# A change to a kernel

A Trainium2 kernel in Tile. Each change is traced through the code before it is run; then its result is given, and at the end why.

## The inputs

From the reference program:

~~~python
D_MODEL = 1024
BATCH = 1
SEQ = 512
DEPTH = 1
CHUNK = 64
D_MIX = D_MODEL
GROUP_W = D_MIX // 4
EPS = 1e-6
SB_HEADS = 4
SB_HEAD_DIM = GROUP_W // SB_HEADS
SB_BLOCK = 128
RG_WIDTH = GROUP_W
RG_BLOCKS = 4
RG_BLOCK_DIM = RG_WIDTH // RG_BLOCKS
RG_CONV = 4
RG_C = 8.0
HG_HEADS = 4
HG_DK = GROUP_W // HG_HEADS
HG_DV = GROUP_W // HG_HEADS
M2_HEADS = 4
M2_HEAD_DIM = GROUP_W // M2_HEADS
M2_GROUPS = 2
M2_STATE = 128
M2_CONV = 4
M2_CONV_DIM = GROUP_W + 2 * M2_GROUPS * M2_STATE
N_EXPERTS = 32
TOP_K = 4
D_FF = D_MODEL
SWIGLU_LIMIT = 7.0
SWIGLU_ALPHA = 1.702
MOE_BLOCK = 128
IN_WIDTHS = ([GROUP_W] * 3
             + [GROUP_W] * 2
             + [GROUP_W] * 4
             + [GROUP_W, M2_CONV_DIM, M2_HEADS])
D_IN = sum(IN_WIDTHS)
kernel_name = "hybrid_sb_rglru_hgrn2_ssd_moe"
_first_inputs = setup_inputs
_narrow_inputs = setup_inputs
~~~

The reference program's inputs, by name, type and shape:

~~~text
x: float32 [1, 512, 1024]
norm_mix_g: float32 [1, 1024]
w_in: float32 [1, 1024, 3332]
sb_norm_g: float32 [1, 256]
rg_conv_w: float32 [1, 4, 256]
rg_conv_b: float32 [1, 256]
rg_wa: float32 [1, 4, 64, 64]
rg_ba: float32 [1, 256]
rg_wx: float32 [1, 4, 64, 64]
rg_bx: float32 [1, 256]
rg_lambda: float32 [1, 256]
rg_norm_g: float32 [1, 256]
hg_lower_bounds: float32 [1, 256]
hg_norm_g: float32 [1, 256]
m2_conv_w: float32 [1, 4, 768]
m2_conv_b: float32 [1, 768]
m2_dt_bias: float32 [1, 4]
m2_a_log: float32 [1, 4]
m2_d: float32 [1, 4]
m2_norm_g: float32 [1, 256]
w_out: float32 [1, 1024, 1024]
norm_ffn_g: float32 [1, 1024]
router_w: float32 [1, 1024, 32]
router_b: float32 [1, 32]
moe_w_gu: float32 [1, 32, 1024, 2048]
moe_b_gu: float32 [1, 32, 2048]
moe_w_down: float32 [1, 32, 1024, 1024]
moe_b_down: float32 [1, 32, 1024]
final_norm_g: float32 [1024]
~~~

## The kernel

This version passes the check below. Parts that the changes do not touch are left out, as marked.

~~~python
import concourse.bass as bass
import concourse.tile as tile
from concourse import mybir
from concourse.bass import ds
from concourse.masks import make_identity
from concourse._compat import with_exitstack
from contextlib import ExitStack
import concourse._compat as _compat
def _quiet(msg, *args, **kwargs):
    pass
_compat.warn_once_per_call_stack = _quiet
try:
# ... lines 13 to 16 left out
FR = mybir.dt.float32r
# ... lines 18 to 21 left out
OP = mybir.AluOpType
PSUM = bass.MemoryType.PSUM
T, D, KD, NT = 512, 1024, 8, 4
EPS = 1e-6
T4, T2, S2 = 16, 6, 4
LAG = 5
AH1 = 2
K1 = 7
# ... lines 30 to 44 stand in the diff
SEQ, BIG = "LL" + 4 * "HLHLL" + 5 * "HL", 2
NSP = 3
FIN = "aaqqrAQrASQrAQrSSS"
def moe_consts(tc, a, keep, ra, early, ident, gcol, bgu, bd):
    nc = tc.nc
    cw = early[:, 0:512]
# ... lines 51 to 53 left out
    it = ra.tile([128, T], I32, name="it_i")
    nc.gpsimd.iota(it, pattern=[[1, T]], base=0, channel_multiplier=0)
    iota = c["iota"] = keep.tile([128, T], F32, name="iota")
# ... lines 57 to 65 left out
    nc.vector.scalar_tensor_tensor(pc[:, 4:5], pc[:, 4:5], 131072.0, pc[:, 3:4], op0=OP.mult, op1=OP.subtract)
    krow = c["krow"] = cw[:, 0:32]
    nc.vector.tensor_scalar(krow, iota[:, 0:32], -2.0, 0.0, op0=OP.add, op1=OP.min)
    nc.vector.scalar_tensor_tensor(krow, krow, 131072.0, iota[:, 0:32], op0=OP.mult, op1=OP.subtract)
# ... lines 70 to 73 left out
    of = c["onef"] = cw[:, 96:224]
    nc.gpsimd.memset(of, 1.0)
    tris = ra.tile([128, 128], F32, name="tris")
    nc.gpsimd.affine_select(tris, of, pattern=[[1, 128]], compare_op=OP.is_gt, fill=0.0, base=0, channel_multiplier=-1)
# ... lines 78 to 80 left out
    nc.gpsimd.tensor_copy(c["tri3"], tris[0:32, None, 0:32].to_broadcast([32, 3, 32]))
    c["rb"] = cw[:, 384:416]
    nc.sync.dma_start(c["rb"], a["router_b"].to_broadcast([128, NE]))
    c["gB"] = ra.tile([128, D], F32, name="gB")
    nc.sync.dma_start(c["gB"], a["norm_ffn_g"].to_broadcast([128, D]))
    c["rw"] = ra.tile([128, KD, NE], F32, name="rw")
    nc.sync.dma_start(c["rw"], a["router_w"][0].rearrange("(k p) e -> p k e", p=128))
    nc.gpsimd.tensor_tensor(c["rw"], c["rw"], gcol[:, :, None].to_broadcast([128, KD, NE]), op=OP.mult)
# ... lines 89 to 91 left out
    for r, n in enumerate(HCAP):
# ... lines 93 to 95 left out
    nc.gpsimd.tensor_copy(mv[:, :, :, 0], pc[:, 0:1, None].to_broadcast([128, NT, NTB]))
# ... lines 97 to 99 left out
def moe_biases(tc, a, bp, st, r_):
    nc = tc.nc
    bgu = bp.tile([96, 2048], BF, name="bgu")
    bd = bp.tile([96, D], FR, tag="yS", name="bd")
    r_["b"] = bgu, bd
    bst = [st[0:96, 0:1024], st[0:96, 1024:2048]]
    def load(f):
        src = a["moe_b_down"][0] if f == 2 else a["moe_b_gu"][0, :, 1024 * f:1024 * f + 1024]
        for s in range(3):
            nc.gpsimd.dma_start(bst[f % 2][32 * s:32 * s + 32, :], src)
    load(0)
    load(1)
    yield
    for f in range(2):
        cols = slice(1024 * f, 1024 * f + 1024)
        b = bst[f]
        nc.scalar.activation(bgu[:, cols], b, AF.Copy)
        nc.vector.tensor_tensor(b, b, bgu[:, cols], op=OP.subtract)
        yield
        nc.scalar.activation(bgu[32:64, cols], b[32:64, :], AF.Copy)
        nc.scalar.activation(bgu[64:96, cols], b[64:96, :], AF.Copy)
        nc.vector.tensor_tensor(b[64:96, :], b[64:96, :], bgu[64:96, cols], op=OP.subtract)
        yield
        nc.scalar.activation(bgu[64:96, cols], b[64:96, :], AF.Copy)
        if f == 0:
            load(2)
    yield
    nc.scalar.activation(bd, bst[0], AF.Copy)
    nc.vector.tensor_tensor(bd[64:96, :], bst[0][64:96, :], bd[64:96, :].bitcast(F32), op=OP.subtract)
    yield
def moe_chunk(nc, ring, a, reg, q, parts=1):
    w = ring.tile([128, 2048], F32, name="wch")
# ... lines 132 to 141 left out
def light_bias(nc, hp, c, sel):
    hh = hp.tile([128, 1024], F32, name="h")
    h = [hh[64 * (q % 2):64 * (q % 2) + 64, 512 * (q // 2):512 * (q // 2) + 512] for q in range(4)]
    for q in range(4):
# ... lines 146 to 158 stand in the diff
        s.order = []
        for j in range(NE + 1):
            s.order += [(j, q) for q in range(8)] if j < NE else []
            s.order += [(j - 1, q) for q in range(8, 12)] if j else []
    def upto(s, n):
        while len(s.got) < min(n, 12 * NE):
            j, q = s.order[len(s.got)]
            if j not in s.reg:
                s.reg[j] = j if j < 2 else s.nc.sync.value_load(s.rt.ordi[0:1, s.rank[j]:s.rank[j] + 1], min_val=0, max_val=NE - 1)
            s.got[j, q] = moe_chunk(s.nc, s.slots, s.a, s.reg[j], q, 2 if (j, q) == (NE - 1, 11) else 1)
    def before(s, j):
        s.upto(12 * j + 8)
    def of(s, j):
        return lambda q: s.got[j, q]
class Router:
# ... lines 174 to 181 stand in the diff
        r.ordo = tb.tile([1, 33], I32, name="ordo")
        r.eps = tb.tile([128, 1], F32, name="eps_m")
        r.nc.gpsimd.memset(r.eps, EPS)
        rt = tb
        r.ssq = rt.tile([128, NT], F32, name="ssq2")
        r.rtm = rt.tile([128, NT], F32, name="rtm")
# ... lines 188 to 194 stand in the diff
        r.mx = c["max"]
        r.mi = c["maxi"]
        r.mf = rt.tile([128, NT, 4], F32, name="mf")
        r.oh = early[:, 1024:1536].rearrange("p (i e x) -> p i e x", e=NE, x=4)
        r.ge = c["ge"]
        r.gs = rt.tile([128, NT], F32, name="gs")
        r.pm = r.lg
    def bank(r):
        return r.mp.tile([128, 512], F32, name="m")
    def rstd_a(r, o, i_, scale):
        r.nc.scalar.activation(o, i_, AF.Ln, bias=r.eps, scale=scale)
        r.nc.scalar.activation(o, o, AF.Exp, scale=-0.5)
    def rstd_b(r, o, i_, scale, tmp, eng=None):
        e = eng or r.nc.vector
        e.tensor_scalar(i_, i_, scale, EPS, op0=OP.mult, op1=OP.add)
# ... lines 210 to 212 left out
        e.tensor_tensor(o, o, tmp, op=OP.mult)
    def tile(r, i, banks=None):
        nc, c = r.nc, r.c
        h = r.acc[:, i, :]
# ... lines 217 to 223 stand in the diff
                nc.tensor.transpose(ps_[b][:, 128 * k:128 * k + 128], h[:, 512 * b + 128 * k:512 * b + 128 * k + 128], c["ident"])
        for b in range(2):
            o = hT[:, 4 * b:4 * b + 4, :].rearrange("p k n -> p (k n)")
            if b and i > 2:
                nc.vector.tensor_copy(o, ps_[b])
# ... lines 229 to 235 stand in the diff
            nc.tensor.matmul(pl[:, 0:NE], hT[:, k, :], c["rw"][:, k, :], start=k == 0, stop=k == KD - 1)
        r.rstd_a(ri, r.ssq[:, i:i + 1], 1.0 / D)
        r.rstd_b(ri, r.ssq[:, i:i + 1], 1.0 / D, r.rtm[:, i:i + 1])
        yield
        lg = r.lg[:, i, :]
        nc.vector.scalar_tensor_tensor(lg, pl[:, 0:NE], ri, c["rb"], op0=OP.mult, op1=OP.add)
# ... lines 242 to 244 left out
        nc.vector.tensor_tensor(r.oh[:, i], r.mf[:, i, None, :].to_broadcast([128, NE, 4]),
                                c["iota"][:, 0:NE, None].to_broadcast([128, NE, 4]), op=OP.is_equal)
        nc.vector.tensor_reduce(r.msk[:, i, :], r.oh[:, i], axis=mybir.AxisListType.X, op=OP.add)
        nc.vector.tensor_copy(r.mskb[:, i], r.msk[:, i, None, :].to_broadcast([128, 3, NE]))
        yield
        pq = ps_[1][:, 0:NE]
# ... lines 251 to 282 stand in the diff
        nc = r.nc
# ... lines 284 to 292 stand in the diff
        x0 = r.wk.tile([128, 1024], F32, tag="yL", name="x0")
        xp = r.wk.tile([128, KD, 128], F32, name="xp")
        for b in range(2):
            o = x0[:, 512 * b:512 * b + 512]
            if b:
                nc.vector.tensor_copy(o, r.p0[b])
            else:
                nc.scalar.activation(o, r.p0[b], AF.Copy)
        for b in range(2):
            p = r.p0[b]
# ... lines 303 to 307 left out
            else:
                nc.scalar.activation(o, p, AF.Copy)
        return xp
    def tables(r):
        nc, c, rt = r.nc, r.c, r.tb
# ... lines 313 to 323 left out
        sc = r.sc = rt.tile([96, 8], F32, name="sc")
        cnt, kc, rank = (sc[:, i:i + 1] for i in range(3))
        r.wt = r.wk.tile([128, 1024], FR, tag="aH", name="wt")
# ... lines 327 to 334 left out
        pmT = r.pmT = r.wk.tile([128, 1024], F32, tag="yH", name="pmT")[0:32, 0:T]
        nc.scalar.activation(pmT, pt[0:32, :], AF.Copy)
# ... lines 337 to 346 left out
    def more(r):
        nc, c, rt = r.nc, r.c, r.tb
        pc, iota, pk, PM, sc = c["pc"], c["iota"], r.pk, r.PM, r.sc
        cnt, kc, rank, cap, ov, nb, st, t0 = (sc[:, i:i + 1] for i in range(8))
        nc.vector.tensor_tensor(r.ge, r.mx[:, :, 0:4], r.mx[:, :, 0:1].to_broadcast([128, NT, 4]), op=OP.subtract)
# ... lines 352 to 354 left out
        nc.vector.tensor_tensor(r.ge, r.ge, r.gs[:, :, None].to_broadcast([128, NT, 4]), op=OP.mult)
        nc.vector.tensor_tensor(r.oh, r.oh, r.ge[:, :, None, :].to_broadcast([128, NT, NE, 4]), op=OP.mult)
# ... lines 357 to 361 left out
        nc.vector.tensor_tensor(r.gm[:, :, 1, :], gm, r.gm[:, :, 0, :].bitcast(F32), op=OP.subtract)
# ... lines 363 to 367 left out
        nc.vector.tensor_tensor(ov, cnt, cap, op=OP.subtract)
        nbt = rt.tile([96, 4], F32, name="nbt")
# ... lines 370 to 377 left out
        nc.vector.tensor_scalar(bm, iota[0:96, 0:32], st, None, op0=OP.subtract)
# ... lines 379 to 392 left out
        gmT = r.gmT = r.wk.tile([128, 1024], FR, tag="yL", name="gmT")[0:96, 0:T]
# ... lines 394 to 397 left out
        nc.scalar.activation(gmT, pg[0:96, :], AF.Copy)
# ... lines 399 to 405 left out
        for x in range(3, 6):
            nc.vector.tensor_copy(mv[:, :, :, x], gp)
            if x < 5:
                nc.vector.tensor_tensor(gp, gp, mv[:, :, :, x], op=OP.subtract)
# ... lines 410 to 412 left out
        nc.vector.tensor_tensor(r.posP[:, :, 32:64], p[:, 0:128].rearrange("p (i r) -> p i r", r=32),
                                ob[:, None, :].to_broadcast([128, NT, 32]), op=OP.subtract)
        yield
    def bdown(r):
        nc = r.nc
        for i in range(NT):
# ... lines 419 to 421 left out
                                 start=True, stop=True)
            for dh in range(2):
                o = r.acc[:, i, 512 * dh:512 * dh + 512]
# ... lines 425 to 431 stand in the diff
    ps = {"m": mp}
    def bank():
        return ps["m"].tile([128, 512], F32, name="m")
    def pair():
# ... lines 436 to 442 stand in the diff
            u.kind, u.col, u.n, u.base, u.halves, u.S = kind, col, n, base, False, None
            u.rep = {"H": 1, "L": 2, "B": 4}[kind]
            u.m = n * u.rep
            u.c, Unit.made = Unit.made, Unit.made + 1
            if col is not None:
                u.pos, u.mv, u.sel = posP[:, :, col:col + 1], mv[:, :, col, :], PMb[:, col:col + 1]
    H, L = list(range(1, NHV)), list(range(NHV, NE))
# ... lines 450 to 458 left out
    loads.rt, loads.rank = rt, [us[0].col for us in seq]
    seq[-1][0].halves = True
    for e in range(2):
        seq[e][0].sel = rt.sel0[:, e:e + 1]
    groups, rest = [], []
    for j, us in enumerate(seq):
# ... lines 465 to 476 left out
    tg = wk.tile([128, Unit.made + 1, 2], F32, name="tg")
    ix = wk.tile([128, len(groups) + 1], I32, name="ix")
    nc.gpsimd.memset(ix, 0)
    def onehot(u):
        u.G = wk.tile([128, NT, 128], BF, name="G", bufs=2)
        s = [128, NT, u.rep, u.n]
        nc.vector.tensor_tensor(u.G[:, :, 0:u.m].rearrange("p i (x n) -> p i x n", x=u.rep), u.pos[:, :, :, None].to_broadcast(s),
                                iota[:, None, None, u.base:u.base + u.n].to_broadcast(s), op=OP.is_equal)
# ... lines 485 to 491 left out
    def fetch(g):
# ... lines 493 to 496 left out
        rows = wk.tile([128, D], F32, name="rows", bufs=2)
        nc.gpsimd.indirect_dma_start(rows[0:m, :], None, rt.xd[:, :], bass.IndirectOffsetOnAxis(ap=ix[0:m, g:g + 1], axis=0),
                                     bounds_check=T - 1, oob_is_err=False)
        return rows, m
    def turn(g, rows, m, banks):
        u = groups[g][0][0]
        if u.kind == "H":
            xx = early.tile([128, 2, KD, 128], FR, tag="xx", name="xx")
# ... lines 505 to 513 left out
        for b in range(2):
            p = banks[b][:, 0:4 * m].rearrange("p (k n) -> p k n", n=m)
            if u.kind == "H":
                nc.scalar.activation(u.xH[:, 4 * b:4 * b + 4, :], p, AF.Copy)
            elif b:
                nc.vector.tensor_copy(xp[:, 4:8, 0:m], p)
            else:
                nc.scalar.activation(xp[:, 0:4, 0:m], p, AF.Copy)
        if u.kind == "H":
            for b in range(2):
                p = banks[b][:, 0:4 * m].rearrange("p (k n) -> p k n", n=m)
# ... lines 525 to 537 stand in the diff
                s.made.append((wh, wl))
                n -= 1
        def take(s):
            s.used += 1
            if len(s.made) < s.used:
                s.used -= 1
                s.make((10 ** 6, 0), 1)
                s.used += 1
            return s.made[s.used - 1]
    def three(ps_, xh, xl, wh, wl, start, stop):
        for z, (x, w) in enumerate(((xh, wh), (xh, wl), (xl, wh))):
            for q in range(2):
                nc.tensor.matmul(ps_[q], x, w[:, 512 * q:512 * q + 512], start=start and z == 0, stop=stop and z == 2)
    def bias(u, hh):
# ... lines 552 to 561 left out
        for q in range(4):
            nc.tensor.matmul(u.h[q], u.sel.to_broadcast([96, n]), c["bgu"][:, 512 * q:512 * q + 512], start=True, stop=False)
    def gemm1(us, chunk, k, splits, limit):
        W = chunk(k)
        last = k == KD - 1
        for u in us:
            if u.kind == "H":
                for half in range(2):
                    wh, wl = splits.take()
                    three(u.h[2 * half:2 * half + 2], u.xH[:, k, :], u.xL[:, k, :], wh, wl, False, last)
                    splits.make(limit)
# ... lines 573 to 577 left out
    def act(us):
        for u in us:
            u.av = wk.tile([128, 256], F32, name="avB") if u.kind == "B" else wk.tile([128, 1024], F32, name="av")
            do = []
            for o, hv in u.views:
                m, n = hv.shape[0], hv.shape[1] // 2
                g = s2p.tile([128, 512], F32, tag="s2", name="ag")[0:m, 0:n]
# ... lines 585 to 591 left out
    def back(us):
        for u in us:
            if u.kind == "B":
# ... lines 595 to 597 left out
                u.aT = s2p.tile([128, 512], F32, tag="s2", name="aT")[:, 0:256].rearrange("p (j q n) -> p j q n", j=2, q=4)
                nc.scalar.activation(u.aT.rearrange("p j q n -> p (j q n)"), p[:, 0:256], AF.Copy)
# ... lines 600 to 602 left out
            for b, p in enumerate(ps_):
# ... lines 604 to 606 left out
            if u.kind == "H":
                aH = wk.tile([128, KD, 128], FR, name="aH")
                aL = wk.tile([128, KD, 128], FR, name="aL")
                u.aH, u.aL = aH[:, :, 0:m], aL[:, :, 0:m]
                pv = [p[:, 0:4 * m].rearrange("p (k n) -> p k n", n=m) for p in ps_]
                for b in range(2):
                    nc.scalar.activation(u.aH[:, 4 * b:4 * b + 4, :], pv[b], AF.Copy)
                for b in range(2):
                    nc.vector.tensor_tensor(u.aL[:, 4 * b:4 * b + 4, :], pv[b], u.aH[:, 4 * b:4 * b + 4, :].bitcast(F32), op=OP.subtract)
            else:
                u.aT = wk.tile([128, 4, 2, 64], F32, name="aTL")
                nc.scalar.activation(u.aT.rearrange("p k g n -> p (k g n)"), ps_[0], AF.Copy)
    def gemm2(us, chunk, f, splits, limit):
        for u in us:
            if f == (1 if u.kind == "B" else 0):
                u.y = [pair()[:, 0:512]] if u.kind == "B" else [bank()[0:u.m, :] for _ in range(2 if u.kind == "H" else 1)]
            if u.kind == "H":
                wh, wl = splits.take()
                three(u.y, u.aH[:, f, :], u.aL[:, f, :], wh, wl, f == 0, f == KD - 1)
                splits.make(limit)
            elif u.kind == "B":
                if f % 2:
                    for j in range(2):
                        W = down_tile(chunk, f - 1 + j)
# ... lines 631 to 634 left out
            else:
                W = down_tile(chunk, f)
# ... lines 637 to 640 left out
    def yout(us):
        for u in us[::-1]:
            if u.kind == "H":
                n = u.n
                u.yH = wk.tile([128, 2, 512], FR, name="yH")[0:n]
                u.yL = wk.tile([128, 2, 512], FR, name="yL")[0:n]
                for j in range(2):
                    nc.scalar.activation(u.yH[:, j, :], u.y[j], AF.Copy, scale=u.gate[0:n, :])
                for j in range(2):
                    nc.vector.scalar_tensor_tensor(u.yL[:, j, :], u.y[j], u.gate[0:n, :], u.yH[:, j, :].bitcast(F32), op0=OP.mult, op1=OP.subtract)
                continue
            ny[0] += 1
            u.yS = (bp if ny[0] % 2 else wk).tile([128, 2, 512], FR, tag="yS", name="yS")
            y = u.y[0]
            if u.halves:
                nc.scalar.activation(u.yS[:, 0, :], y, AF.Copy, scale=u.gate)
                nc.vector.scalar_tensor_tensor(u.yS[:, 1, :], y, u.gate, u.yS[:, 0, :].bitcast(F32), op0=OP.mult, op1=OP.subtract)
# ... lines 658 to 662 left out
            for dh, s_, o_ in parts:
                nc.scalar.activation(u.yS[s_, dh, :], y[s_, :], AF.Copy, scale=u.gate[s_, :])
            for dh, s_, o_ in parts:
                nc.vector.scalar_tensor_tensor(u.yS[o_, dh, :], y[s_, :], u.gate[s_, :], u.yS[s_, dh, :].bitcast(F32), op0=OP.mult, op1=OP.subtract)
    def hot(us):
        for u in us:
            if u.S is None:
                u.S = wk.tile([128, T], FR, name="S", bufs=3)[0:u.m]
                nc.vector.tensor_scalar(u.S, iota[0:u.m, :], u.tok[0:u.m, :], None, op0=OP.is_equal)
    def add(us, i, cols=slice(0, D)):
        hh = pair()
        for dh in range(2):
# ... lines 675 to 677 left out
            for u in us:
# ... lines 679 to 681 left out
                elif u.halves:
                    r_ = slice(64 * dh, 64 * dh + 64)
                    todo += [(Si[r_, :], u.yS[r_, 0, :]), (Si[r_, :], u.yS[r_, 1, :])]
                else:
                    todo.append((Si, u.yS[:, dh, :]))
            for z, (s, y) in enumerate(todo):
                nc.tensor.matmul(hh[:, 512 * dh:512 * dh + 512], s, y, start=z == 0, stop=z == len(todo) - 1)
        o = acc[:, i, cols]
        nc.vector.tensor_tensor(o, o, hh[:, cols], op=OP.add)
    splits = Splits([loads.of(j) for j, us in enumerate(seq) if us[0].kind == "H"])
    heavy = [j for j, us in enumerate(seq) if us[0].kind == "H"]
    where = {}
    for g, us in enumerate(groups):
# ... lines 695 to 701 left out
    def prepare():
# ... lines 703 to 705 left out
        if g not in hots:
            for u, _ in groups[g]:
                onehot(u)
            hots.add(g)
        elif g < 2 or g - 2 in turned:
            for u, _ in groups[g]:
# ... lines 712 to 721 left out
    def steps(*gens):
        for g in gens:
            yield from g
    def run(g, n=1000):
        for _ in range(n):
            if next(g, "end") == "end":
                return
    loads.before(1)
    xp = rt.places0()
    for e in range(2):
        seq[e][0].xT = xp[:, :, 64 * e:64 * e + 64]
    first = steps(rt.tables(), rt.more())
# ... lines 734 to 736 left out
            yield
            ids(seq[e][0])
            yield
    pending = []
# ... lines 741 to 746 stand in the diff
            ps["m"] = ctx.enter_context(tc.tile_pool(name="m2", bufs=2, space=PSUM, side="right"))
        if j >= 1:
            loads.before(j + 1)
        if j == 0:
            u.views, u.h = [(0, rt.h0[0])], rt.h0[1]
# ... lines 752 to 758 left out
        after = heavy.index(j - 1) if j and seq[j - 1][0].kind == "H" else None
        for k in range(KD):
            gemm1(us, loads.of(j), k, splits, (hi, 16))
# ... lines 762 to 778 left out
            if kind == "L" and j > 1:
                if k == 3:
                    hot(pending)
                if after is not None and k > 4:
                    splits.make((after, 24), 1)
# ... lines 784 to 797 left out
        if j == 1:
            bd = rt.bdown()
        for f in range(KD):
            if pk == "H" and len(prev) == 1 and pending and f < NT:
                add(pending, f)
            gemm2(prev, loads.of(j - 1), f, splits, limit)
# ... lines 804 to 811 left out
            if pk == "L" and j + 1 < N and seq[j + 1][0].kind == "H" and f > 4:
                splits.make((heavy.index(j + 1), 16), 1)
# ... lines 814 to 820 left out
    for f in range(KD):
        gemm2(seq[-1], loads.of(N - 1), f, splits, None)
# ... lines 823 to 825 left out
    def final(order):
        fB = sp.tile([128, 2048], F32, tag="w", name="fB")[:, 0:D]
        nc.scalar.dma_start(fB, a["final_norm_g"].rearrange("(o d) -> o d", o=1).to_broadcast([128, D]))
# ... lines 829 to 831 left out
        def rstd(i):
            v, w, b, ri, t_ = cols[i]
            b = b if i in apart else rt.eps
            nc.scalar.activation(ri, w, AF.Ln, bias=b, scale=1.0 / D)
            nc.scalar.activation(ri, ri, AF.Exp, scale=-0.5)
            nc.gpsimd.tensor_scalar(w, w, 1.0 / D, b, op0=OP.mult, op1=OP.add)
            nc.gpsimd.tensor_tensor(t_, ri, w, op=OP.mult)
            nc.gpsimd.tensor_tensor(t_, t_, ri, op=OP.mult)
            nc.gpsimd.tensor_scalar(t_, t_, -0.5, 1.5, op0=OP.mult, op1=OP.add)
            nc.gpsimd.tensor_tensor(ri, ri, t_, op=OP.mult)
        fo = [wk.tile([128, D], F32, tag=x, name="fo") for x in ("aH", "aL", "yH", "yL")]
        apart = set()
        def square(i, s_):
            o = sp.tile([128, 2048], F32, tag="w", name="fsq")[:, s_]
            first = s_.stop < D
            nc.scalar.activation(o, acc[:, i, s_], AF.Square, accum_out=cols[i][0 if first else 1])
            if first:
                apart.add(i)
                nc.gpsimd.tensor_scalar(cols[i][2], cols[i][0], 1.0 / D, EPS, op0=OP.mult, op1=OP.add)
        def scale(i, s_):
            nc.vector.scalar_tensor_tensor(fo[i][:, s_], acc[:, i, s_], cols[i][3], fB[:, s_], op0=OP.mult, op1=OP.mult)
            nc.sync.dma_start(out[0, 128 * i:128 * i + 128, s_], fo[i][:, s_])
        do = {"a": lambda i, s_: add(seq[-1], i, s_), "q": square, "r": lambda i, s_: rstd(i), "s": scale}
# ... lines 855 to 862 left out
    nblk = nc.values_load(rt.ordo[0:1, 32:33], min_val=0, max_val=32)
    with tc.If(nblk > 0):
        with tc.For_i(0, nblk, 1) as b, tc.manual_schedule():
            u = Unit("H", None, 128)
            u.c = Unit.made - 1
# ... lines 868 to 900 left out
def tile_kernel(ctx, tc, a, out):
    nc = tc.nc
    idp = ctx.enter_context(tc.tile_pool(name="idp", bufs=1))
    mp_es = ctx.enter_context(ExitStack())
    mp = mp_es.enter_context(tc.tile_pool(name="mp", bufs=4, space=PSUM, side="right"))
# ... lines 906 to 910 left out
    const = br_es.enter_context(tc.tile_pool(name="const", bufs=1))
# ... lines 912 to 921 left out
    def mbank():
        return mp.tile([128, 512], F32, name="m")
# ... lines 924 to 939 left out
    for _ in range(3):
# ... lines 941 to 976 left out
    ssq = const.tile([128, NT], F32, name="ssq")
    rst = const.tile([128, NT], F32, name="rst")
# ... lines 979 to 984 left out
    for i in range(NT):
        scr = prep.tile([128, D], F32, name="scr", bufs=2)
        ri = rst[:, i:i + 1]
        nc.scalar.activation(scr, xin[:, i, :], AF.Square, accum_out=ssq[:, i:i + 1])
        nc.scalar.activation(ri, ssq[:, i:i + 1], AF.Ln, bias=eps_t, scale=1.0 / D)
        nc.scalar.activation(ri, ri, AF.Exp, scale=-0.5)
# ... lines 991 to 1003 left out
    class Item:
        def __init__(s, block, j, evac, tok=None):
            s.block, s.j, s.evac, s.tok = block, j, evac, tok
            s.last = j == (1 if tok is None else 3)
# ... lines 1008 to 1060 left out
        for _ in range(n):
            next(filler, None)
    raw = {}
    def to_raw(name, sl, scale=None):
# ... lines 1065 to 1140 left out
        for lv in (0, 1, 2, 3, 4):
# ... lines 1142 to 1172 left out
    def a_z(u):
        i, hp, W = u["i"], u["hp"], u["W"]
# ... lines 1175 to 1187 left out
    def a_keep(u):
        W = u["W"]
# ... lines 1190 to 1196 left out
    def a_scan(u):
        for hh in range(2):
            r_ = lambda t_: t_[:, hh, :u["W"]][:, ::-1]
# ... lines 1200 to 1220 left out
    def side(g, n=1):
        for _ in range(n):
            if next(g, "end") == "end":
                return
    def emit(order, gens, rest=True):
        for x in order:
            side(gens[x])
        if rest:
            for g in gens.values():
                side(g, 1000)
    mHL = [[mixtp.tile([128, 4, T], FR, name=f"m{x}") for x in "HL"], None]
    def m_(x, k):
        return mHL[k // 4][x][:, k % 4, :]
    def bt(name):
        return mixtp.tile([128, 4, T], F32, tag="mcd", bufs=2, name=name)
    def norm_out(os, mats, cnt, gname, k0, gates=None, bank=mbank):
        sqs = []
        for o in os:
            sqs.append(t2("sq"))
            nc.scalar.activation(sqs[-1], o, AF.Square)
        yield
        for j, o in enumerate(os):
            if not (mats == "all" and j):
                p = bank()
                if mats == "all":
                    for q, sq in enumerate(sqs):
# ... lines 1247 to 1251 left out
                nc.scalar.activation(rr, p, AF.Ln, bias=eps_t, scale=1.0 / cnt)
                nc.scalar.activation(rr, rr, AF.Exp, scale=-0.5)
# ... lines 1254 to 1257 left out
            nc.scalar.activation(m_(0, k0 + j), m, AF.Copy)
            nc.vector.tensor_tensor(m_(1, k0 + j), m, m_(0, k0 + j).bitcast(F32), op=OP.subtract)
# ... lines 1260 to 1263 left out
    nc.vector.tensor_tensor(lb[:, 0, :], lbx, lbx, op=OP.subtract)
# ... lines 1265 to 1267 left out
    nc.vector.tensor_tensor(lb[:, 0, :], lb[:, 0, :], lb[:, 0, :], op=OP.subtract)
# ... lines 1269 to 1271 left out
    csT = mixp.tile([36, T], FR, name="csT")
    nc.gpsimd.memset(csT.bitcast(F32), 0.0)
    sel4 = mixp.tile([36, 4], FR, name="sel4")
    nc.vector.tensor_tensor(sel4, ident[0:36, 0:4], ident[0:36, 32:36], op=OP.add)
    def d_small():
# ... lines 1277 to 1293 left out
        nc.vector.scalar_tensor_tensor(da.rearrange("p (i h) -> p i h", h=4), dt.rearrange("p (i h) -> p i h", h=4), -1.0,
                                       nA[:, None, :].to_broadcast([128, NT, 4]), op0=OP.mult, op1=OP.mult)
# ... lines 1296 to 1302 left out
        nc.vector.tensor_tensor(rem, tot, cs, op=OP.subtract)
# ... lines 1304 to 1311 left out
        nc.vector.tensor_tensor(csT[32:36, :], p[:4, :], csT[0:4, :].bitcast(F32), op=OP.subtract)
# ... lines 1313 to 1336 left out
    def c_dec(lv):
        cG = r_["cG"]
        ex = t2("ex").rearrange("p (i b) -> p i b", i=2)
        ey = t2("ey").rearrange("p (i b) -> p i b", i=2)
        if lv == 0:
            ev = lambda t_: t_.rearrange("p i (b two) -> p i b two", two=2)
            nc.scalar.activation(ex, ev(cG)[:, :, :, 1], AF.Exp)
            nc.scalar.activation(ey, ev(cG)[:, :, :, 1], AF.Exp, scale=-1.0)
        else:
            m = 1 << lv
# ... lines 1347 to 1353 stand in the diff
    def c_qk(lv):
        ex, ey = exy.pop(lv)
        cq, ck, K = raw["cq"], raw["cf"], r_["K"][lv % 2]
        if lv == 0:
            ev = lambda t_: t_.rearrange("p i (b two) -> p i b two", two=2)
            Q = qs[lv] = t4("qb")
# ... lines 1360 to 1363 left out
        else:
            m = 1 << lv
            bl = lambda t_: t_.rearrange("p i (b j) -> p (i b) j", j=2 * m)
            xv = ex.rearrange("p i (b j) -> p (i b) j", j=m)
            nc.vector.tensor_tensor(xv, bl(cq)[:, :, m:], xv, op=OP.mult)
            qs[lv] = ex
            nc.vector.tensor_tensor(bl(K)[:, :, :m], bl(ck)[:, :, :m], ey.rearrange("p i (b j) -> p (i b) j", j=m), op=OP.mult)
    def b_all():
        bx, lam = raw["bx"], raw["lam"]
        b0, b1 = bt("b0"), bt("b1")
        brr, big, bth, mu = b0[:, 0:2, :], b0[:, 2:4, :], b1[:, 0:2, :], b1[:, 2:4, :]
        for j in range(2):
            for x, (o, bn) in enumerate(((brr, "rg_ba"), (big, "rg_bx"))):
                p = mbank()
                nc.tensor.matmul(p, wab[:, 2 * x + j, :], bx[:, j, :], start=True, stop=True)
                nc.scalar.activation(o[:, j, :], p, AF.Sigmoid, bias=col(bn, j))
# ... lines 1380 to 1386 stand in the diff
        nc.scalar.preload_act_table_set("natural_log_exp_and_others")
# ... lines 1388 to 1404 stand in the diff
    r_, exy, qs = {}, {}, {}
    def c_prep():
        cf, cq = raw["cf"], raw["cq"]
# ... lines 1408 to 1410 left out
        cG = r_["cG"] = t4("cG")
# ... lines 1412 to 1424 left out
        r_["K"] = [t4("kb") for _ in range(2)]
        nc.gpsimd.memset(r_["K"][1], 0.0)
# ... lines 1427 to 1429 left out
    def a_out():
        va = raw["va"].rearrange("p i (b c) -> p (i b) c", b=2)
        oA = r_["oA"] = t4("oA")
        for hp in range(2):
            p = pbank()
            for j in range(NT):
                for hh in range(2):
                    h = 2 * hp + hh
                    nc.tensor.matmul(p[64 * hh:64 * hh + 64, 128 * j:], va[:, j, 64 * h:64 * h + 64],
                                     ablk(h, j, 0, T - 128 * j), start=j == 0, stop=j == NT - 1)
            nc.scalar.activation(oA[:, hp, :], p, AF.Copy)
        del p
        yield
    def n_a():
        yield from norm_out([r_["oA"][:, 0, :], r_["oA"][:, 1, :]], "all", 256, "sb_norm_g", 0)
# ... lines 1445 to 1449 left out
    emit(ORDA, {"z": each(a_z), "e": each(a_evac), "k": each(a_keep), "s": each(a_scan), "x": each(a_exp), "t": each(a_tr),
                "f": filler, "D": sD, "R": rc, "C": c_prep(), "b": sB, "O": a_out(), "n": nA}, False)
    cG, cq, ck = r_["cG"], raw["cq"], raw["cf"]
    vi = raw["vi"].rearrange("p i (b c) -> p (i b) c", b=2)
    sc = [t4(f"sc{hh}").rearrange("p a (x t) -> p a x t", t=128) for hh in range(2)]
    def c_mm(lv):
        out_ = []
        n = 64 if lv else 128
        K, Q = r_["K"][lv % 2], qs.pop(lv)
        for cp in range(2):
            for hh in range(2):
# ... lines 1461 to 1463 left out
                for c2 in range(2):
                    for ti in range(2):
                        c = 2 * cp + c2
                        for o, w in {5: ((0, 32), (64, 32)), 6: ((0, 64),)}.get(lv, ((0, 128),)):
                            qo = o // 2 if n == 64 else 0
                            qn = w if lv > 4 else n
# ... lines 1470 to 1473 left out
    def c_post(lv, out_):
        m = 1 << lv
        for dst, pv in out_:
            if lv == 0:
                nc.vector.tensor_tensor(dst, pv, lvm[0][:, None, :].to_broadcast([128, 4, 128]), op=OP.mult)
            elif lv <= 4:
                mk = lvm[lv].rearrange("p (b j) -> p b j", j=2 * m)[:, None, :, m:].to_broadcast([128, 4, 64 // m, m])
                nc.vector.copy_predicated(dst.rearrange("p x (b j) -> p x b j", j=2 * m)[:, :, :, m:], mk,
                                          pv.rearrange("p x (b j) -> p x b j", j=m))
            elif lv == 5:
                nc.scalar.activation(dst[0:32, :, 32:64], pv[0:32, :, 0:32], AF.Copy)
                nc.scalar.activation(dst[64:96, :, 96:128], pv[64:96, :, 32:64], AF.Copy)
            else:
                nc.scalar.activation(dst[0:64, :, 64:128], pv[0:64, :, :], AF.Copy)
    LT = []
    LO = lambda h, j, lo, n: LT[4][:, 256 * h + lo:256 * h + lo + n] if j == 2 else LT[h][:, AO[j] + lo:AO[j] + lo + n]
    def d_decay(h):
        pr = mbank()
        nc.tensor.matmul(pr, sel4[:, h:h + 1].to_broadcast([36, 128]), csT, start=True, stop=True)
        yield
        for j in range(NT):
            nc.vector.tensor_scalar(LO(h, j, 0, 128), pr[:, 128 * j:128 * j + 128], cs[:, 4 * j + h:4 * j + h + 1], 0.0,
                                    op0=OP.subtract, op1=OP.min)
# ... lines 1497 to 1511 left out
    b4 = lambda t_: t_.rearrange("p i (c j) -> p (i c) j", j=128)
    outs = []
    def step(f, *lvs):
# ... lines 1515 to 1522 stand in the diff
    fill(100)
    proj_es.close()
    ring = ctx.enter_context(tc.tile_pool(name="ring", bufs=RING, side="right"))
    s2p = ctx.enter_context(tc.tile_pool(name="s2p", bufs=S2, side="right"))
    wx = [br_es.enter_context(tc.tile_pool(name="wx", bufs=1))]
    nwo = []
    won = []
    for k in range(0, KD, 2):
        w = ring.tile([128, 2048], F32, name="wch")
# ... lines 1532 to 1534 left out
    for _ in range(3):
        w = ring.tile([128, 2048], F32, name="wch")
        LT.extend((w[:, 0:1024], w[:, 1024:2048]))
    hg = ring.tile([128, 2048], F32, name="wch")
    bp = ctx.enter_context(tc.tile_pool(name="bp", bufs=1, side="right"))
# ... lines 1540 to 1546 left out
    def c_end():
        eG = r_["qh"] = t4("eG")
        nc.scalar.activation(eG, cG, AF.Exp)
        dl_ = r_["dl"] = t4("dd")
        nc.vector.tensor_tensor(b4(dl_), b4(cG)[:, :, 127:128].to_broadcast([128, 8, 128]), b4(cG), op=OP.subtract)
        yield
        nc.scalar.activation(dl_, dl_, AF.Exp)
        nc.vector.tensor_copy(gl, eG.rearrange("p i (c j) -> p i c j", j=128)[:, :, :, 127])
        nc.vector.tensor_tensor(eG, eG, cq, op=OP.mult)
# ... lines 1556 to 1562 stand in the diff
                keep.append(ring.tile([128, 2048], FR, tag="wch", name="wos"))
            woH, woL = (keep[-1][:, 1024 * c2 + 512 * x:1024 * c2 + 512 * x + 512] for x in range(2))
        else:
            nwo.append(n)
            if len(nwo) % 3 == 0 and wx:
                woH, woL = (wx[0].tile([128, 512], FR, name=f"wx{x}") for x in "HL")
            else:
                woH, woL = (s2p.tile([128, 512], FR, tag="s2", name=f"wo{x}") for x in "HL")
        w = won[n][:, 512 * c2:512 * c2 + 512]
        nc.scalar.activation(woH, w, AF.Copy)
        nc.vector.tensor_tensor(woL, w, woH.bitcast(F32), op=OP.subtract)
        return woH, woL
    def wo_mm(p, i, k, c2, woH, woL):
        for q, (x, ww) in enumerate(((0, woH), (0, woL), (1, woH))):
# ... lines 1577 to 1597 left out
    def d_score(g, j):
        n = T - 128 * j
# ... lines 1600 to 1602 left out
    def d_loop():
        pscore = d_score(0, 0)
        for i2 in range(2):
# ... lines 1606 to 1610 left out
            nc.vector.tensor_tensor(xd[:, 2 * i2:2 * i2 + 2].rearrange("p i h c -> p (i h) c"),
                                    p.rearrange("p (x c) -> p x c", c=64),
                                    dt[:, 8 * i2:8 * i2 + 8][:, :, None].to_broadcast([128, 8, 64]), op=OP.mult)
        gj = [(g, j) for g in range(2) for j in range(NT)]
        for x, (g, j) in enumerate(gj):
            n = T - 128 * j
# ... lines 1617 to 1635 left out
    def c_state():
        oC = r_["oC"] = [pbank(), pbank()]
        dl_, qh = r_["dl"], r_["qh"]
        for c in range(NT):
            t0 = 128 * c
            if c < NT - 1:
# ... lines 1642 to 1645 left out
                nc.scalar.activation(kn, pt[:, 0:256], AF.Copy)
# ... lines 1647 to 1658 left out
            if c < NT - 1:
# ... lines 1660 to 1665 left out
                for ti in range(2):
                    if c == 0:
                        nc.vector.tensor_copy(st[:, ti, :], pu[:, 64 * ti:64 * ti + 64])
                    else:
                        nc.vector.scalar_tensor_tensor(st[:, ti, :], st[:, ti, :], gl[:, ti, c:c + 1],
# ... lines 1671 to 1677 stand in the diff
    pa = [[mbank() for _ in range(2)] for _ in range(2)]
    th0 = wo_steps(pa, 0)
# ... lines 1680 to 1686 stand in the diff
    br_es.close()
    wx.clear()
    hp = ctx.enter_context(tc.tile_pool(name="hp", bufs=2, space=PSUM))
# ... lines 1690 to 1704 stand in the diff
    def residual(p, i):
        for c2 in range(2):
            o = acc[:, i, 512 * c2:512 * c2 + 512]
            nc.vector.tensor_tensor(o, o, p[c2], op=OP.add)
        yield
    def router():
        et = early.tile([128, 2048], F32, tag="xx", name="early")
        r_["mc"] = moe_consts(tc, a, tb, ra, et, ident, gcol, bgu, bd)
# ... lines 1713 to 1719 stand in the diff
        loads.upto(n)
# ... lines 1721 to 1727 stand in the diff
        r_["rt"].h0 = light_bias(nc, hp, r_["mc"], r_["rt"].sel0[:, 0:1])
        yield
    gens = {"w": wo_steps(pb, 2, lambda n: min(LAG, 3 + 2 * ((n + 2) // 4))), "k": router(), "i": residual(pa[0], 0),
            "j": residual(pa[1], 1), "h": residual(pb[0], 2), "r": last(),
# ... lines 1732 to 1739 stand in the diff
        "moe_b_down", "final_norm_g"]
def kernel(**inputs):
    import numpy as _np
    import concourse.bacc as _bacc
# ... lines 1744 to 1750 left out
    out = nc.dram_tensor("out_0_dram", (1, T, D), F32, kind="ExternalOutput").ap()
# ... lines 1752 to 1755 left out
~~~

## The check

Each version is built for the chip and then run in the instruction-level simulator with its race detector on. The run must end, and the outputs must be finite and agree with the reference within bounds. A version can fail by a data race, a semaphore race, a deadlock, NaN or inf, wrong values, a read of memory that it has not written, or a refusal by the build. The simulator fills memory that was never written with NaN and refuses most reads of bytes that still belong to an earlier tile. Tile gives a tile its slot at its first write; tiles of one tag take their slots in the order in which the code first writes them, while other ready work may be reordered; a deadlock over slots is found when the kernel is built.

## Change 1, to the kernel above

~~~diff
--- before.py
+++ after.py
@@ -30,15 +30,15 @@
 DP = [2, 3, 1]
 ORDA = 'RzzeksxzefRfftffkesfkxsfztfexfftfzCkfsCzefxDkfffestxCkzffDsxtfezksDffxffDDffebtkCsxffDtfftfDCfOffbb'
 ORD0 = 'uvcnfpcfnvupfcufvfvpunffnbcfffpufnfbf'
-ORD1 = 'lcxpvcluelldblllelpmddbcepddssssddbsddss'
+ORD1 = 'lcxpvcluelldblllelpmddbcepddssmssmddmbsmddmssm'
 ORD2 = 'wnwnwnwwnonowwowowwo'
-ORD3 = 'wwwwiwwwkpwjpwwqwpqwwwqpppwwhpwgwqqawapwwqawwqraaabbbgybbbgg'
+ORD3 = 'wwwwiwwwkpwjpwwqwpqwwwqpppwwhpwgwqqawapwwqawwqrgybbaagbbbg'
 PAR = [("sb_norm_g", 2), ("rg_conv_w", 8), ("rg_conv_b", 2), ("rg_ba", 2), ("rg_bx", 2),
        ("rg_lambda", 2), ("rg_norm_g", 2), ("hg_lower_bounds", 2), ("hg_norm_g", 2), ("m2_conv_w", 24),
        ("m2_conv_b", 6), ("m2_norm_g", 2), ("norm_ffn_g", 8)]
 NE = 32
 LIMIT = 7.0
-RING, MORE, THIRD = 8, 2, 1
+RING, MORE, ONCE = 8, 3, 2
 NTB = 64
 HCAP, BASE, LCAP = (128, 120, 104, 104, 96, 96, 88, 80, 80, 72, 72, 72, 72), 32, 64
 NHV = len(HCAP)
@@ -146,13 +146,14 @@
         nc.tensor.matmul(h[q], sel.to_broadcast([96, 64]), c["bgu"][:, 512 * q:512 * q + 512], start=True, stop=False)
     return hh, h
 class Slots:
-    def __init__(s, ring, more):
-        s.ring, s.more, s.third, s.n = ring, more, None, 0
+    def __init__(s, ring, more, once):
+        s.ring, s.more, s.once, s.n = ring, more, once, 0
     def tile(s, *args, **kw):
-        n = s.n % (MORE + RING + THIRD) - MORE
+        n = s.n
         s.n += 1
-        pool = s.more if n < 0 else s.third if 0 <= n - (RING - 1) < THIRD else s.ring
-        return pool.tile(*args, **kw)
+        if MORE <= n < MORE + ONCE:
+            return s.once.tile(*args, **kw)
+        return (s.more if (n if n < MORE else n - ONCE) % (MORE + RING) < MORE else s.ring).tile(*args, **kw)
 class Loads:
     def __init__(s, nc, slots, a):
         s.nc, s.slots, s.a, s.rt, s.got, s.reg = nc, slots, a, None, {}, {}
@@ -174,8 +175,7 @@
     def __init__(r, tc, a, acc, mp, tb, ra, c, hg, early, xd):
         r.hg, r.xd = hg, xd
         r.tc, r.nc, r.a, r.acc, r.mp, r.tb, r.ra, r.c = tc, tc.nc, a, acc, mp, tb, ra, c
-        r.xnH = ra.tile([128, NT, D], FR, name="xnH")
-        r.xnL = ra.tile([128, NT, D], FR, name="xnL")
+        r.junk = ra.tile([128, D], F32, name="junk")
         r.posP = tb.tile([128, NT, NTB], F32, name="posP")
         r.PMb = tb.tile([96, NTB], BF, name="PMb")
         r.ordi = tb.tile([1, 32], I32, name="ordi")
@@ -188,7 +188,7 @@
         r.rst = rt.tile([128, NT], F32, name="rst2")
         r.sel0 = rt.tile([96, 2], BF, name="sel0")
         r.nc.vector.tensor_scalar(r.sel0, c["iota"][0:96, 0:2], c["pc"][0:96, 3:4], None, op0=OP.is_equal)
-        r.G0 = ra.tile([128, NT, 128], FR, name="G0")
+        r.G0 = ra.tile([128, NT, 128], F32, name="G0")
         misc = early[:, 512:1024]
         r.lg, r.msk = (misc[:, 128 * x:128 * x + 128].rearrange("p (i e) -> p i e", e=NE) for x in range(2))
         r.mskb = misc[:, 256:448].bitcast(BF).rearrange("p (i s e) -> p i s e", s=3, e=NE)
@@ -217,7 +217,6 @@
         hT = r.ra.tile([128, KD, 128], F32, name="hT")
         hg = r.hg[:, 1024 * (i % 2):1024 * (i % 2) + 1024]
         ri = r.rst[:, i:i + 1]
-        xh = r.xnH[:, i, :]
         ps_ = banks or [r.bank(), r.bank()]
         for b in range(2):
             for k in range(4):
@@ -229,7 +228,7 @@
             else:
                 nc.scalar.activation(o, ps_[b], AF.Copy)
         nc.vector.tensor_tensor(hg, h, c["gB"], op=OP.mult)
-        nc.scalar.activation(xh, h, AF.Square, accum_out=r.ssq[:, i:i + 1])
+        nc.scalar.activation(r.junk, h, AF.Square, accum_out=r.ssq[:, i:i + 1])
         yield
         pl = ps_[0]
         for k in range(KD):
@@ -251,32 +250,16 @@
         for j in range(i + 1):
             nc.tensor.matmul(pq, c["trib"] if j == i else c["oneb"], r.mskb[:, j, 0, :],
                              start=j == 0, stop=j == i)
-        if i < NT - 2:
-            nc.scalar.activation(hg, hg, AF.Copy, scale=ri)
-            r.store(i)
-            nc.scalar.activation(xh, hg, AF.Copy)
-        else:
-            nc.scalar.activation(xh, hg, AF.Copy, scale=ri)
+        nc.scalar.activation(hg, hg, AF.Copy, scale=ri)
+        r.store(i)
         yield
         pm = r.pm[:, i, :]
         nc.vector.scalar_tensor_tensor(pm, pq, 1.0, r.msk[:, i, :], op0=OP.add, op1=OP.mult)
         nc.vector.tensor_tensor(r.G0[:, i, :].rearrange("p (e n) -> p e n", e=2),
                                 c["iota"][:, None, 1:65].to_broadcast([128, 2, 64]),
                                 pm[:, 0:2, None].to_broadcast([128, 2, 64]), op=OP.is_equal)
-        yield
-        r.low(i)
         nc.vector.tensor_scalar(pm, pm, -1.0, None, op0=OP.add)
         yield
-    def low(r, i):
-        nc = r.nc
-        xl, xh = r.xnL[:, i, :], r.xnH[:, i, :].bitcast(F32)
-        hg = r.hg[:, 1024 * (i % 2):1024 * (i % 2) + 1024]
-        if i < NT - 2:
-            nc.vector.tensor_tensor(xl, hg, xh, op=OP.subtract)
-        else:
-            nc.vector.scalar_tensor_tensor(xl, hg, r.rst[:, i:i + 1], xh, op0=OP.mult, op1=OP.subtract)
-            nc.scalar.activation(hg, hg, AF.Copy, scale=r.rst[:, i:i + 1])
-            r.store(i)
     def store(r, i):
         r.nc.gpsimd.dma_start(r.xd[128 * i:128 * i + 128, :], r.hg[:, 1024 * (i % 2):1024 * (i % 2) + 1024])
     def gather0(r):
@@ -284,9 +267,8 @@
         r.p0 = [r.bank(), r.bank()]
         for i in range(NT):
             for b in range(2):
-                for q, x in enumerate((r.xnH, r.xnL)):
-                    nc.tensor.matmul(r.p0[b], r.G0[:, i, :], x[:, i, 512 * b:512 * b + 512],
-                                     start=i == 0 and q == 0, stop=i == NT - 1 and q == 1)
+                o = 1024 * (i % 2) + 512 * b
+                nc.tensor.matmul(r.p0[b], r.G0[:, i, :], r.hg[:, o:o + 512], start=i == 0, stop=i == NT - 1)
             yield
     def places0(r):
         nc = r.nc
@@ -425,7 +407,7 @@
                 nc.vector.tensor_tensor(o, o, ps_[dh], op=OP.add)
             yield
 @with_exitstack
-def moe(ctx, tc, a, out, acc, c, loads, rt, mp, mp_es, hp, s2p, bp, early):
+def moe(ctx, tc, a, out, acc, c, loads, rt, mp, mp_es, hp, s2p, bp, early, once_es):
     nc = tc.nc
     ident, iota, mv = c["ident"], c["iota"], c["mv"]
     posP, PMb = rt.posP, rt.PMb
@@ -436,7 +418,7 @@
         return hp.tile([128, 1024], F32, name="h")
     rt.bank = bank
     wk = rt.wk = ctx.enter_context(tc.tile_pool(name="wk", bufs=1))
-    sp = ctx.enter_context(tc.tile_pool(name="sp", bufs=NSP))
+    sp = None
     class Unit:
         made = 0
         def __init__(u, kind, col, n, base=0):
@@ -525,13 +507,13 @@
                 nc.vector.tensor_tensor(u.xL[:, 4 * b:4 * b + 4, :], p, u.xH[:, 4 * b:4 * b + 4, :].bitcast(F32), op=OP.subtract)
     class Splits:
         def __init__(s, chunks):
-            s.chunks, s.made, s.used = chunks, [], 0
+            s.chunks, s.made, s.used, s.pool = chunks, [], 0, sp
         def make(s, limit, n=NSP):
             while len(s.made) < min(s.used + NSP, 24 * limit[0] + limit[1]) and n:
                 x, f = divmod(len(s.made), 24)
                 q, f = (f // 2, f % 2) if f < 16 else (8 + (f - 16) // 2, f % 2)
                 w = s.chunks[x](q)[:, 1024 * f:1024 * f + 1024]
-                w2 = sp.tile([128, 2048], FR, tag="w", name="w2")
+                w2 = s.pool.tile([128, 2048], FR, tag="w", name="w2")
                 wh, wl = w2[:, 0:1024], w2[:, 1024:2048]
                 nc.scalar.activation(wh, w, AF.Copy)
                 nc.vector.tensor_tensor(wl, w, wh.bitcast(F32), op=OP.subtract)
@@ -741,6 +723,9 @@
     for j, us in enumerate(seq):
         u = us[0]
         kind = u.kind
+        if j == 1:
+            once_es.close()
+            sp = splits.pool = ctx.enter_context(tc.tile_pool(name="sp", bufs=NSP))
         if j == 2:
             mp_es.close()
             hL = ctx.enter_context(tc.tile_pool(name="hL", bufs=1, space=PSUM, side="right"))
@@ -1347,7 +1332,7 @@
             bl = lambda t_: t_.rearrange("p i (b j) -> p (i b) j", j=2 * m)
             dd = t4("dd")
             G_ = bl(cG)
-            nc.vector.tensor_tensor(bl(dd), G_, G_[:, :, m - 1:m].to_broadcast([128, T // m, 2 * m]), op=OP.subtract)
+            (nc.gpsimd if lv in DP else nc.vector).tensor_tensor(bl(dd), G_, G_[:, :, m - 1:m].to_broadcast([128, T // m, 2 * m]), op=OP.subtract)
             nc.scalar.activation(ex.rearrange("p i (b j) -> p (i b) j", j=m), bl(dd)[:, :, m:], AF.Exp)
             nc.scalar.activation(ey.rearrange("p i (b j) -> p (i b) j", j=m), bl(dd)[:, :, :m], AF.Exp, scale=-1.0)
         exy[lv] = ex, ey
@@ -1380,7 +1365,7 @@
         for j in range(2):
             nc.scalar.activation(bth[:, j, :], brr[:, j, :], AF.Tanh, scale=lam[:, 2, j:j + 1])
         nc.scalar.preload_act_table_set("natural_log_exp_and_others")
-        nc.vector.tensor_tensor(big, big, bx, op=OP.mult)
+        nc.gpsimd.tensor_tensor(big, big, bx, op=OP.mult)
         yield
         bg = raw["bg"]
         nc.scalar.activation(bg, bg, AF.Gelu_apprx_tanh)
@@ -1388,17 +1373,17 @@
         yield
         for j in range(2):
             nc.scalar.activation(brr[:, j, :], brr[:, j, :], AF.Exp, scale=lam[:, 1, j:j + 1])
-        nc.scalar.activation(mu, brr, AF.Square)
+        nc.gpsimd.tensor_tensor(mu, brr, brr, op=OP.mult)
         yield
         nc.vector.scalar_tensor_tensor(bth, mu, 1.0, bth, op0=OP.add, op1=OP.mult)
         nc.scalar.activation(bth, bth, AF.Sqrt)
         nc.scalar.preload_act_table_set("natural_log_exp_and_others")
         nc.vector.memset(bth[:, :, 0:1], 1.0)
-        nc.vector.tensor_tensor(big, big, bth, op=OP.mult)
+        nc.gpsimd.tensor_tensor(big, big, bth, op=OP.mult)
         yield
         for j in range(2):
             nc.vector.tensor_tensor_scan(bth[:, j, :], brr[:, j, :], big[:, j, :], 0.0, op0=OP.mult, op1=OP.add)
-        nc.vector.tensor_tensor(bth, bth, bg, op=OP.mult)
+        nc.gpsimd.tensor_tensor(bth, bth, bg, op=OP.mult)
         yield
         yield from norm_out([bth[:, 0, :], bth[:, 1, :]], "all", 256, "rg_norm_g", 2)
     sD, rc, sB = d_small(), rg_const(), b_all()
@@ -1515,8 +1500,6 @@
         for lv in lvs:
             f(lv)
             yield
-    def step1(g):
-        yield next(g)
     cgen = {"c": step(lambda lv: outs.append(c_mm(lv)), *range(7)), "p": step(lambda lv: c_post(lv, outs.pop()), *range(7)),
             "u": step(c_qk, *range(1, 7)), "v": step(c_dec, *range(2, 7))}
     emit(ORD0, {**cgen, "f": filler, "n": nA, "b": sB}, False)
@@ -1556,7 +1539,6 @@
         yield
         nc.vector.tensor_tensor(dl_, dl_, ck, op=OP.mult)
         yield
-    bias_ = moe_biases(tc, a, bp, hg, r_)
     def wo_half(n, c2, keep):
         if keep is not None:
             if c2 == 0:
@@ -1671,7 +1653,7 @@
                                                        pu[:, 64 * ti:64 * ti + 64], op0=OP.mult, op1=OP.add)
                 yield
     emit(ORD1, {"x": xc_silu(), **cgen, "n": nA, "e": c_end(), "l": sL, "d": d_loop(), "s": c_state(), "b": sB,
-                "m": step1(bias_)})
+                "m": moe_biases(tc, a, bp, hg, r_)})
     bgu, bd = r_["b"]
     oC = r_["oC"]
     mHL[1] = [mixtp.tile([128, 4, T], FR, tag="mcd", bufs=2, name=f"m{x}2") for x in "HL"]
@@ -1680,7 +1662,7 @@
     nC = norm_out(oC, blk64, 64, "hg_norm_g", 4, gates=[cg[:, 0, :], cg[:, 1, :]], bank=pbank)
     nD = norm_out(oD, ones, 128, "m2_norm_g", 6, bank=pbank)
     for x in ORD2:
-        side({"n": nC, "o": nD, "w": th0, "m": bias_}[x])
+        side({"n": nC, "o": nD, "w": th0}[x])
     side(nC, 100)
     side(nD, 100)
     ps_es.close()
@@ -1690,15 +1672,14 @@
     accp = ctx.enter_context(tc.tile_pool(name="accp", bufs=1, side="right"))
     tb = ctx.enter_context(tc.tile_pool(name="tb", bufs=1, side="right"))
     early = ctx.enter_context(tc.tile_pool(name="early", bufs=1, side="right"))
-    slots = Slots(ring, ctx.enter_context(tc.tile_pool(name="more", bufs=MORE, side="right")))
+    more = ctx.enter_context(tc.tile_pool(name="more", bufs=MORE, side="right"))
+    once_es = ctx.enter_context(ExitStack())
+    slots = Slots(ring, more, once_es.enter_context(tc.tile_pool(name="once", bufs=ONCE, side="right")))
     loads = Loads(nc, slots, a)
     ra = ra_es.enter_context(tc.tile_pool(name="ra", bufs=1, side="right"))
     acc = accp.tile([128, NT, D], F32, name="acc")
     for i in range(NT):
         nc.sync.dma_start(acc[:, i, :], a["x"][0, 128 * i:128 * (i + 1), :])
-    for _ in range(8):
-        side(th0)
-        side(bias_)
     side(th0, 100)
     hh_ = [hp.tile([128, 1024], F32, name="h") for _ in range(2)]
     pb = [[h_[:, 0:512], h_[:, 512:1024]] for h_ in hh_]
@@ -1713,7 +1694,7 @@
         rt = r_["rt"] = Router(tc, a, acc, mp, tb, ra, r_["mc"], hg, et, xdr)
         for x, i in (("p", 0), ("q", 1), ("a", 2)):
             gens[x] = rt.tile(i)
-        chunks(MORE)
+        chunks(MORE + ONCE)
         gens["g"] = rt.gather0()
         yield
     def chunks(n):
@@ -1721,7 +1702,7 @@
     def last():
         side(gens["w"], 100)
         mix_es.close()
-        chunks(MORE + RING - 1)
+        chunks(MORE + ONCE + RING - 1)
         gens["b"] = r_["rt"].tile(3)
         yield from residual(pb[1], 3)
     def bias0():
@@ -1732,8 +1713,7 @@
             "y": bias0()}
     emit(ORD3, gens)
     ra_es.close()
-    slots.third = ctx.enter_context(tc.tile_pool(name="third", bufs=THIRD, side="right"))
-    moe(tc, a, out, acc, r_["mc"], loads, r_["rt"], mp, mp_es, hp, s2p, bp, early)
+    moe(tc, a, out, acc, r_["mc"], loads, r_["rt"], mp, mp_es, hp, s2p, bp, early, once_es)
 _INS = ["x", "norm_mix_g", "w_in", "sb_norm_g", "rg_conv_w", "rg_conv_b", "rg_wa", "rg_ba", "rg_wx", "rg_bx",
         "rg_lambda", "rg_norm_g", "hg_lower_bounds", "hg_norm_g", "m2_conv_w", "m2_conv_b", "m2_dt_bias", "m2_a_log",
         "m2_d", "m2_norm_g", "w_out", "norm_ffn_g", "router_w", "router_b", "moe_w_gu", "moe_b_gu", "moe_w_down",
~~~

### Trace

1. The hunks, in order.
 - Constants: ORD1 and ORD3 reordered; MORE 2→3, THIRD dropped, ONCE=2.
 - Slots: new placement of the `wch` chunk tiles over the pools more, once and ring.
 - Router: `xnH`/`xnL` go, `junk` [128,1024] F32 comes; `G0` becomes F32; Square writes `junk`.
 - `tile`: every i scales `hg` in place and stores it; `low` and one yield go. `gather0` multiplies `G0` by `r.hg` directly.
 - `moe`: `sp` starts as None and opens at j==1 after `once_es.close()`; Splits uses `s.pool`.
 - `c_dec`: the subtract moves to gpsimd for lv in DP. `b_all`: four products move to gpsimd, one of them from ScalarE Square.
 - `moe_biases` runs entirely inside ORD1; `step1` and the later `bias_` calls go.
 - `once` opens above `more`; chunk counts become MORE+ONCE and MORE+ONCE+RING-1.

2. ORD1 and biases. The first `m` stands where it stood, so the first write of `hg` (load(0) into `bst`) keeps its place among the ring tiles. The generator is created in the dict and drained by `emit(..., rest=True)`, so `bgu, bd = r_["b"]` after the emit finds the key. load(2) overwrites `bst[0]` only after the last `nc.scalar.activation(bgu[64:96, cols], b[64:96, :], AF.Copy)` of f=0. The f=1 pass uses `bst[1]`, and `bd` is then made from `bst[0]`. The router writes `hg` later in the code than all of this. Tile tracks those dependencies. No printed use of `bias_` or `step1` remains.

3. Slots by hand, MORE=3, ONCE=2, RING=8. n=0..2 give more. n=3,4 give once. n=5 gives 3 % 11 = 3, ring. n=12 gives 10, ring. n=13 gives 11 % 11 = 0, more slot of chunk 0. n=16 gives 14 % 11 = 3, ring. Before the first reuse there are 13 slots, then a period of 11, which equals the old 2+8+1.
 `chunks(MORE)` became `chunks(5)`, and the `last` count became 12: 3 more, 2 once, 7 ring. The eighth ring slot is left for `hg`, still live then; chunk 12 is asked for by `loads.before(1)` in `moe`, after all reads of `hg`. That call runs to upto(20), and chunks 13 to 18 wait for reads by gemm1 of j=0, chunk 19 for one by gemm1 of j=1, that stand later in the code. The old version likewise asked for 20 chunks over 11 slots. Order of use: 0..7 in gemm1 j=0, 8..15 in gemm1 j=1, 16..19 in gemm2 of unit 0. Each chunk waits on one consumed earlier, so no cycle forms.

4. Does `once` close while something still needs it? Chunks 3 and 4 are (0,3) and (0,4), read by gemm1 with k=3,4 in trip j=0. The close stands in trip j=1, after those reads. On the right side, `ra` was opened after `once` and `ra_es.close()` precedes `moe`; the one printed pool that `moe` opens before that point is `wk`, on the other side. So `once` is on top. Bytes that `sp` takes over wait for the old tiles' releases.

5. Is `sp` None at any use? `Splits.make` reads `s.pool`. seq[0] and seq[1] are "L" by `SEQ = "LL" + ...`, and gemm1 takes splits only for kind "H". The early makes are guarded by `j > 1`, or by the next unit being H, first at j=1, where the pool has just opened. `final` reads `sp` as a closure variable, set by then. Closed.

6. Space. Router stage, per partition: minus 32 KiB for xnH and xnL, plus 4 for junk, plus 8 for the third `more` slot, plus 16 for `once`: 4 KiB less. `moe` at j=0: more+once is 40 KiB against more+third+sp at 16+8+24 = 48. From j=1: 24+24 = 48, equal.

7. `hg` has only two halves, `i % 2`, and `gather0` now reads them. Could tile 2 overwrite half 0 before gather step 0? New `tile` has five visible segments: S1 (transposes, `hg = h*gB`), S2, S3, S4 (scale, store), S5 (G0). Lines 242 to 244 are left out; the old ORD3 gave `a` and `b` exactly six calls each for six visible segments, which fits no hidden yield. The new string gives each five.
 Walking ORD3: `p` has had seven calls before the first `g`, so tile 0 is complete. g1 reads half 0 and G0[0]. Then q4, q5, and only then a1 writes half 0.
 Next a2, a3, `r`, then g2 reads half 1 and G0[1], q being complete. Only then b1 writes half 1. Then b2, a4, a5, and g3 reads half 0 with G0[2]. Then b3, b4, b5, and g4 reads half 1. Each gather step reads scaled data and precedes the overwrite. The stores are reads of `hg` issued before the overwrite too, so Tile orders them.

8. PSUM slots: `mp` has four banks. p takes two, q two, p0 two after p, a two after q5. Now b1 stands before a4 and a5, while p0 and a's second bank are live. Does b wait for ever? a's `ps_[0]` is last read in S3. Its `ps_[1]` is freed by the `pm` read in a5, later in the code. Does a4 or a5 need anything of b's blocked transposes? a4 reads mskb[0..2], `hg` half 0 and `rst[2]`; a5 reads pq, msk[2], iota and writes G0[2], pm[2]. b1 and b2 write hT, half 1, junk, ssq[3], rst[3], rtm[3]. Even were `hg` or `rst` followed as one tile, their b writes come from acc, gB and ssq, not from b's PSUM. a's hT reads end in S2. So a4 and a5 are ready work that may go ahead, and b then gets its bank. This costs a wait, not a cycle.

9. Gather arithmetic. Both operands are F32, N=512 is one bank, start at i==0 and stop at i==3, and p0[0] and p0[1] are separate banks. Interleaved groups elsewhere lie in other banks, so `first_mm`, which per the Trainium skill's PSUM page clears the bits of one bank, does not meet them. A one-hot in F32 selects rows at least as precisely as the former H+L sum.

10. `junk` is written only by ScalarE and never read; the accumulator output goes to its own column of ssq. No printed read of xnH, xnL or `low` is left.

11. Moved operations. `dd`, `cG`, `b0` and `b1` are SBUF tiles, so the rule that GpSimd cannot touch PSUM is kept; `bx` and `bg` come from `raw`, whose making is left out, though the matmul reads `bx` as moving operand, which places it in SBUF. bl(dd) is [128, T//m, 2m], with a stride-0 broadcast as in the existing gpsimd product on `rw`. `mu = brr*brr` replaces Square with the same value. The GPSIMD page of the Trainium skill warns that successive Pool instructions are no barrier between cores, but these are lane-wise, each core on its own partitions, and Tile adds the cross-engine waits.

12. Weighing. No fault follows from the printed lines. The riskiest new access is the gather from the two-half `hg`, closed by the ORD3 order g1 before a1 and g2 before b1. Next is b1 ahead of a5 over four PSUM banks, closed by a4 and a5 not depending on b's banks. The forecast is a pass, with residual doubt over slot scheduling and left-out lines.

Verdict before the run: it passes the check (chance of passing: 82 in 100).

### Result

The version deadlocked.

~~~text
DeadlockException: Deadlock detected!
Tile m_2815 (needed by I-2820, InstMatmult from kernel.py::223) is waiting for a slot of tag 'm' (without tag= or offset=, a tile's tag is its name) of pool 'mp' (bufs=4); all of that tag's slots are held by m_2726, m_2727, m_2742, m_2814.
Tile wch_2878 (needed by I-2879, InstDMACopy from kernel.py::134) is waiting for a slot of tag 'wch' (without tag= or offset=, a tile's tag is its name) of pool 'ring' (bufs=8); all of that tag's slots are held by wch_1824, wch_2790, wch_2792, wch_2794, wch_2796, wch_2798, wch_2800, wch_2802.
If the tiles on a line above must be live at the same time, raise bufs= for their tag or give some of them another tag.
  line 1732, in kernel: with tile.TileContext(nc) as tc:
~~~

## Trying a fix

All four `mp` banks are held when I-2820, a transpose, needs m_2815. Counting back fits `b1`: m_2814 and m_2815 are its pair. m_2726 and m_2727 fit `p0`, held until `places0`. m_2742 is then tile 2's bank, needed until `pm` reads `pq` in `a5`. The new ORD3 tail `rgybbaag` puts `b1` before `a4` and `a5`; the old tail ended tile 2 first. Step 8 saw this but counted on `a4` and `a5` going ahead; the build did not get them through, likely because work queued behind the blocked transposes did not overtake them. wch_2878 fits chunk 12, waiting for `hg` (wch_1824), which tile 3 and the gather still need: a consequence. The repair here is to end tile 2 before tile 3 takes banks; order alone does it, without a fifth bank.

~~~diff
--- before.py
+++ after.py
@@ -33,5 +33,5 @@
 ORD1 = 'lcxpvcluelldblllelpmddbcepddssmssmddmbsmddmssm'
 ORD2 = 'wnwnwnwwnonowwowowwo'
-ORD3 = 'wwwwiwwwkpwjpwwqwpqwwwqpppwwhpwgwqqawapwwqawwqrgybbaagbbbg'
+ORD3 = 'wwwwiwwwkpwjpwwqwpqwwwqpppwwhpwgwqqawapwwqawwqrgyaabbgbbbg'
 PAR = [("sb_norm_g", 2), ("rg_conv_w", 8), ("rg_conv_b", 2), ("rg_ba", 2), ("rg_bx", 2),
        ("rg_lambda", 2), ("rg_norm_g", 2), ("hg_lower_bounds", 2), ("hg_norm_g", 2), ("m2_conv_w", 24),
~~~

With `rgyaabbg`, tile 2's last bank read stands before `b1`, so `p0` and tile 3 fit four banks in plain code order. The gather stays right: g2 reads half 1 before `b1` overwrites it, and g3 follows `a5`. Finishing tile 3 frees `hg` for chunk 12. No space total changes. What remains is a second fault hidden behind the deadlock, such as the chunk slots or the late opening of `sp`. Chance of passing: 80 in 100.

The patched version passed the check.

The run confirms that ending tile 2 before tile 3 takes banks removes the deadlock, and that no second fault stood behind it; the patched version was not run on a chip. It cures the fault and keeps the change but for one detail of `ORD3`: `b1` and `b2` no longer stand before `a4` and `a5`, so that overlap is given up. Why tile 2's calls did not overtake was a guess, marked "likely", and stays open.

## Why change 1 failed

A tile's slot comes back only after its last use. In straight code, outside `If` and loop blocks, an order of emission is safe without any help from the scheduler if, in code order, the live tiles of a tag never outnumber its `bufs`. Here 2 + 1 + 2 banks are wanted of four: the gather's pair, tile 2's second bank and tile 3's pair.

Before the change the tail `raaabbb` kept the count at four. It ended tile 2's work on `pq` before tile 3's first call, so nothing had to be moved ahead. The message shows that the build found no order from the new tail, but not what held tile 2's later calls back.

On a chip. The build stops while the instructions are being ordered, so no program exists and nothing reaches a chip.

The trace in hindsight. Step 8 reached the place and closed it wrongly. It counted the banks correctly, then ended: "So a4 and a5 are ready work that may go ahead, and b then gets its bank. This costs a wait, not a cycle." It tested data dependencies and took it that tile 2's later TensorE matmuls would be moved past tile 3's stalled transposes. That liberty was assumed, not closed by a line.

What stood in print: `bbaa` against the old `aaabbb`, `bufs=4`, and `ps_[1]` in use as `pq` until `pm`. Step 12 repeated the closure and forecast a pass.

Step 7's gather order holds, and it holds in the patched version too. Step 3's slot count agrees with the message, and it was right that chunk 12 waits for `hg`. With the order of calls mended, that wait ended as well.

To carry over. When a change to an emission order starts one piece of work before another has made the last use of its tiles of the same tag, count that tag's live tiles in code order. If the count exceeds `bufs` and the releasing work includes instructions that stand behind the waiting write on the same engine, do not close it by expecting the scheduler to move them ahead where `manual_schedule` holds that engine to the written order.
